# A change to a kernel

A Trainium2 kernel in Tile. Each change is traced through the code before it is run; then its result is given, and at the end why.

## The inputs

From the reference program:

~~~python
D_MODEL = 1024
BATCH = 1
SEQ = 256
DEPTH = 2
GRID_W = 64
CTX_LEN = 256
EPS = 1e-6
F32 = jnp.float32
MLA_HEADS = 8
MLA_NOPE = 64
MLA_ROPE = 32
MLA_V = 64
MLA_Q_LORA = 256
MLA_KV_LORA = 128
ROPE_NF = MLA_ROPE // 4
ROPE_BASE = 10000.0
Q_BLOCK = 128
HY_CH = 512
HY_ORDER = 2
HY_BANDS = 16
HY_EMB_DIM = 1 + 2 * HY_BANDS
HY_FILTER_WIDTH = 64
HY_SIN_FREQ = 1.0
HY_DECAY_TARGET = 1e-2
HY_FAST_DECAY = 0.3
HY_SLOW_DECAY = 1.5
HY_MIN_DECAY = math.log(HY_DECAY_TARGET) / HY_SLOW_DECAY
HY_MAX_DECAY = math.log(HY_DECAY_TARGET) / HY_FAST_DECAY
AB_IN = MLA_Q_LORA + MLA_KV_LORA + MLA_ROPE + (HY_ORDER + 1) * HY_CH
AB_OUT = MLA_HEADS * MLA_V + HY_CH
HG_EXPAND = 128
HG_HEADS = D_MODEL // HG_EXPAND
HG_WIDTH = HG_HEADS * HG_EXPAND
HG_CHUNK = 64
FFN_HIDDEN = 2816
N_EVEN = (DEPTH + 1) // 2
N_ODD = DEPTH // 2
kernel_name = 'hybrid_mla_hyena_hgrn2_prefix_dit'
~~~

The reference program's inputs, by name, type and shape:

~~~text
x: float32 [1, 256, 1024]
c: float32 [1, 1024]
ctx: float32 [1, 256, 1024]
c_ctx: float32 [1024]
mod_w: float32 [2, 1024, 6144]
mod_b: float32 [2, 6144]
norm1_g: float32 [2, 1024]
norm2_g: float32 [2, 1024]
ffn_w_up: float32 [2, 1024, 5632]
ffn_conv_w: float32 [2, 3, 5632]
ffn_conv_b: float32 [2, 5632]
ffn_w_down: float32 [2, 2816, 1024]
ab_w_in: float32 [1, 1024, 1952]
mla_q_norm_g: float32 [1, 256]
mla_w_q_b: float32 [1, 256, 768]
mla_kv_norm_g: float32 [1, 128]
mla_w_kv_b: float32 [1, 128, 1024]
hy_conv_w: float32 [1, 3, 1536]
hy_conv_b: float32 [1, 1536]
hy_w1: float32 [1, 33, 64]
hy_b1: float32 [1, 64]
hy_w2: float32 [1, 64, 64]
hy_b2: float32 [1, 64]
hy_w3: float32 [1, 64, 2048]
hy_bias: float32 [1, 2, 512]
ab_w_out: float32 [1, 1024, 1024]
hg_w_in: float32 [1, 1024, 5120]
hg_lb_logits: float32 [2, 2, 1024]
hg_norm_g: float32 [1, 128]
hg_w_out: float32 [1, 1024, 1024]
final_norm_g: float32 [1024]
~~~

## The kernel

This version passes the check below. Parts that the changes do not touch are left out, as marked.

~~~python
import math
from contextlib import ExitStack, contextmanager
import numpy as np
import concourse.bass as bass
import concourse.tile as tile
from concourse import mybir
F32 = mybir.dt.float32
F32R = mybir.dt.float32r
U8 = mybir.dt.uint8
AF = mybir.ActivationFunctionType
ALU = mybir.AluOpType
AX = mybir.AxisListType
PSUM = bass.MemoryType.PSUM
D = 1024
SEQ = 256
HID = 2816
NHB = HID // 128
EPS = 1e-6
# ... lines 19 to 29 stand in the diff
    for par in range(2):
        ang = 2.0 * np.pi * np.outer(2 * tp + par, f) / 512.0
        mats += [np.cos(ang), np.sin(ang)]
    for par in range(2):
        ang = 2.0 * np.pi * np.outer(f, 2 * tp + par) / 512.0
        mats += [np.cos(ang) / 256.0, np.sin(ang) / 256.0]
    c["dft"] = np.stack(mats, axis=1).reshape(128, 8 * 128).astype(np.float32)
    order = np.concatenate([np.arange(0, 256, 2), np.arange(1, 256, 2)])
# ... lines 38 to 42 left out
    lo, hi = math.log(1e-2) / 1.5, math.log(1e-2) / 0.3
# ... lines 44 to 47 left out
    row = np.repeat(np.arange(rows), 64).astype(np.float32)
    col = np.tile(np.arange(64), rows).astype(np.float32)
# ... lines 50 to 54 left out
        for half in range(2):
# ... lines 56 to 70 left out
NC0 = 128
OFF = dict(zip([n for n, _ in COLS], np.cumsum([0] + [k for _, k in COLS]).tolist()))
def host(inputs):
# ... lines 74 to 76 left out
    src["cols0"], src["cols1"] = np.ascontiguousarray(cols[:, :NC0]), np.ascontiguousarray(cols[:, NC0:])
    hyp = np.zeros((64, 386), np.float32)
    hyp[:33, 0:256] = c.pop("zfeat")
    hyp[:33, 256:320] = inputs["hy_w1"][0]
    hyp[:, 320:384] = inputs["hy_w2"][0]
    hyp[:, 384] = inputs["hy_b1"][0]
    hyp[:, 385] = inputs["hy_b2"][0]
# ... lines 84 to 89 stand in the diff
        self.ctx = ctx
        P = lambda name, bufs, **k: ctx.enter_context(tc.tile_pool(name=name, bufs=bufs, **k))
        self.const = P("const", 1)
        self.wp = P("wp", 1)
        self.RB, self.HB = 2, 4
        self.modb = "sc"
    def pool(self, name, side="left"):
        return self.tc.tile_pool(name=name, bufs=1, side=side, reuse_waits="tile")
# ... lines 98 to 107 left out
    def bank(self, tag):
        return self.ps.tile([128, 512], F32, tag=tag, bufs=self.nbank[tag], name=tag)
    def mmps(self):
        return self.bank("mm")
    def tpps(self):
        return self.bank("tp")
# ... lines 114 to 122 stand in the diff
        k, n = v.shape[1], v.shape[2]
        hi = self.wp.tile([128, 1024], F32R, tag="hi", bufs=self.HB, name="hi")
        lo = self.wp.tile([128, 1024], F32R, tag="lo", bufs=self.HB, name="lo")
        hv = hi[:, : k * n].rearrange("p (k n) -> p k n", k=k)
        lv = lo[:, : k * n].rearrange("p (k n) -> p k n", k=k)
        nc.scalar.copy(hv, v)
        nc.vector.tensor_tensor(lv, v, hv.bitcast(F32), op=ALU.subtract)
        return hv, lv
    def mm3(self, ps, l, r, start, stop):
        mm = self.nc.tensor.matmul
        mm(ps, lhsT=l[0], rhs=r[0], start=start, stop=False)
        mm(ps, lhsT=l[0], rhs=r[1], start=False, stop=False)
        return mm(ps, lhsT=l[1], rhs=r[0], start=False, stop=stop)
# ... lines 136 to 141 left out
    def gemm_b(self, actf, kbs, tiles, W, wkb0, c0, n, evac, last=1, behind=()):
        acc = {t: self.mmps() for t in tiles}
# ... lines 144 to 147 left out
        for g in groups:
            parts = []
            with self.after(behind if g is not groups[0] else ()):
                for c, m in g:
                    raw = self.load_raw(W, wkb0 + c, m, c0, n)
# ... lines 153 to 155 left out
            for t in tiles:
                with self.after(behind if t >= 2 else ()):
                    for s, e, (h, l) in parts:
                        for k in range(e):
                            kk = s + k
                            self.mm3(acc[t][:, :n], actf(kbs[kk], t), (h[:, k, :], l[:, k, :]), kk == 0, kk == nk - 1)
        for t in tiles:
            evac(t, acc[t])
    def setup(self):
        nc, A, const = self.nc, self.A, self.const
        ncol = sum(k for _, k in COLS)
# ... lines 167 to 254 stand in the diff
        return ss
    def modulate(self, pool, xns, s, layer, which, kps=range(4)):
        nc = self.nc
        for kp in kps:
            tp = self.tpps()
            for b in range(2):
                for i in range(2):
                    k = 2 * kp + b
                    nc.tensor.transpose(tp[:, b * 256 + i * 128 : b * 256 + i * 128 + 128],
                                        xns[i][:, k * 128 : k * 128 + 128], self.ident)
            h = pool.tile([128, 2, 256], F32, tag="hm", bufs=2, name="hm")
            for b in range(2):
# ... lines 267 to 273 stand in the diff
            dve = nc.vector.tensor_tensor(lo, h, hi.bitcast(F32), op=ALU.subtract)
        self.anchors = [act.ins, dve.ins]
    @contextmanager
    def after(self, anchors):
        with ExitStack() as st:
            for a in anchors:
                st.enter_context(self.tc.issue_after(a))
            yield
# ... lines 282 to 285 left out
    def resid(self, pool, G, sss=None):
        nc = self.nc
        def mk(c):
            def evac(t, ps):
                tmp = pool.tile([128, 512], F32, tag="rtmp", bufs=2, name="rtmp")
# ... lines 291 to 297 left out
    def act_t(self, kb, t):
        return self.ah[:, kb, t * 128 : t * 128 + 128], self.al[:, kb, t * 128 : t * 128 + 128]
    def conv3(self, y, ps, nseq, w, b):
        nc = self.nc
        nc.scalar.activation(y, ps, AF.Identity, scale=w[1], bias=b)
        yv = y.rearrange("p (s t) -> p s t", s=nseq)
# ... lines 304 to 314 stand in the diff
        gl = gpool.tile([128, pmax, ntok], F32R, name="gl")
# ... lines 316 to 324 stand in the diff
                    for b in (b0, b0 + 1):
# ... lines 326 to 332 stand in the diff
                            for k in range(8):
                                self.mm3(ps[b, kind][:, c], (h[:, k, :], l[:, k, :]),
                                         (self.ah[:, k, c], self.al[:, k, c]), k == 0, k == 7)
                        if sp == spl - 1:
                            ys = []
                            for kind in range(2):
                                y = pool.tile([128, ntok], F32, tag=f"y{kind}", bufs=2, name="y")
# ... lines 340 to 344 left out
                            nc.gpsimd.tensor_tensor(ys[1], ys[0], ys[1], op=ALU.mult)
                            nc.scalar.copy(gh[:, b - p0, :], ys[1])
                            nc.vector.tensor_tensor(gl[:, b - p0, :], ys[1], gh[:, b - p0, :].bitcast(F32), op=ALU.subtract)
                if fillers:
                    fillers.pop(0)()
            gt = lambda kb, t: (gh[:, kb, t * 128 : t * 128 + 128], gl[:, kb, t * 128 : t * 128 + 128])
            mkres = self.resid(gpool, G, sss if p1 == NHB else None)
# ... lines 352 to 357 stand in the diff
        C1, C2, C3 = 6.28125, 0.0019350051879882812, 3.019916e-07
        MAGIC = 12582912.0
        a = pool.tile([64, n], F32, tag="sa", bufs=1, name="sa")
        k = pool.tile([64, n], F32, tag="sk", bufs=1, name="sk")
        nc.vector.tensor_scalar(a, ps, bias, None, op0=ALU.add)
        nc.vector.tensor_scalar(k, a, 1.0 / (2.0 * math.pi), MAGIC, op0=ALU.mult, op1=ALU.add)
        nc.vector.tensor_scalar(k, k, -MAGIC, None, op0=ALU.add)
        for c in (C1, C2, C3):
            nc.vector.scalar_tensor_tensor(a, k, -c, a, op0=ALU.mult, op1=ALU.add)
        nc.vector.tensor_scalar(a, a, 3.1415925, -3.1415925, op0=ALU.min, op1=ALU.max)
        nc.scalar.activation(out, a, AF.Sin)
# ... lines 369 to 387 stand in the diff
        self.win = tmp.tile([128, 2, 512], F32, name="win")
        nc.sync.dma_start(out=self.win.rearrange("p a b -> p (a b)"), in_=A["win"])
        self.dft = sp.tile([128, 8, 128], F32, name="dft")
        nc.sync.dma_start(out=self.dft.rearrange("p a b -> p (a b)"), in_=A["dft"])
        self.K = [None, None]
    def spec_order(self, o, kp, tmp):
        nc, A = self.nc, self.A
        a2, w3 = self.spec_in
        win = self.win
        self.K[o] = kp.tile([128, 4, 512], F32, name=f"kspec{o}")
        pm = []
        for par in range(2):
            hf = tmp.tile([128, 512], F32, tag="hf", bufs=1, name="hf")
            hb = tmp.tile([128, 512], F32, tag="hb", bufs=1, name="hb")
            for d, h in ((0, hf), (1, hb)):
                pp = self.mmps()
                nc.tensor.matmul(pp, lhsT=a2[:, par * 128 : par * 128 + 128],
# ... lines 405 to 414 stand in the diff
            nc.gpsimd.tensor_tensor(m, hf, hb, op=ALU.subtract)
            pm.append((p, m))
        for ri in range(2):
# ... lines 418 to 420 left out
            es = tmp.tile([128, 512], F32, tag="es", bufs=1, name="es")
# ... lines 422 to 424 left out
    def long_conv(self, pool, src, s, o, hf, evac):
        nc = self.nc
        tp = self.bank("cv")
# ... lines 428 to 442 left out
        K = self.K[o]
# ... lines 444 to 458 left out
        ps = self.bank("cv")
        pv = ps.rearrange("p (c r t) -> p c r t", c=2, r=2)
# ... lines 461 to 475 left out
    def tok(self, t):
        return slice(t * 128, t * 128 + 128)
    def mla_z(self, pool, behind):
        nc, A = self.nc, self.A
        zq = [None] * 4
        ss = pool.tile([128, 8], F32, name="mss")
        sq = pool.tile([128, 256], F32, name="msq")
# ... lines 483 to 491 left out
        nc, A = self.nc, self.A
        zq, ss = self.zq, self.mss
# ... lines 494 to 509 left out
        tp = self.tpps()
        for t in range(4):
            nc.tensor.transpose(tp[:96, self.tok(t)], zq[t][:, 320:416], self.ident)
        self.kt = [mp.tile([96, 512], F32, name=f"kt{i}") for i in range(3)]
# ... lines 514 to 529 left out
        nc, A = self.nc, self.A
        raw = pool.tile([128, 640], F32, tag="hraw", bufs=1, name="hraw")
# ... lines 532 to 537 left out
        nc.vector.tensor_tensor(l, raw, h.bitcast(F32), op=ALU.subtract)
        self.hw = (h, l)
    def mla_head(self, pool, h):
# ... lines 541 to 543 left out
        ps = self.bank("sc")
# ... lines 545 to 552 left out
        ps = self.bank("sc")
# ... lines 554 to 561 left out
        for t in range(4):
# ... lines 563 to 574 left out
            dst = (ptx if t < 2 else ptc)[:, :, (t % 2) * 128 : (t % 2) * 128 + 128]
            nc.vector.tensor_copy(dst, tp[:, :n].rearrange("p (j c) -> p j c", c=128))
        self.pt[h % 2] = (ptx, ptc)
    def mla_pv(self, b, direct):
        nc = self.nc
        po = self.bank("po")
# ... lines 581 to 592 left out
    def mla_out(self, b, src=None):
# ... lines 594 to 597 left out
    def hy_proj(self, vx, c, behind=()):
        nc, A = self.nc, self.A
        raw = self.load_raw(A["ab_w_in"][0], 0, 8, 416 + c * 256, 256)
# ... lines 601 to 614 left out
    def layer0(self):
        nc, A, tc = self.nc, self.A, self.tc
        with ExitStack() as lc:
            sp = lc.enter_context(self.pool("hysp"))
            vrx = ExitStack()
            with self.banks("start", mm=4, tp=2, sc=2):
                hctx, rctx = ExitStack(), ExitStack()
                k0 = rctx.enter_context(self.pool("k0", "right"))
                s2x = ExitStack()
# ... lines 624 to 647 stand in the diff
                second = self.anchors
# ... lines 649 to 656 stand in the diff
                vx = [vxp.tile([128, 4, 512], F32, tag=f"vx{i}", bufs=1, name=f"vx{i}") for i in range(2)]
                hp = hctx.enter_context(self.pool("hyc"))
                mctx = ExitStack()
                mp = mctx.enter_context(self.pool("mla"))
            with self.banks("attn", mm=2, sc=2, cv=2, tp=1, po=1):
# ... lines 662 to 669 stand in the diff
                def conv2(s, hf):
                    def ev(pv):
                        x2 = self.conv_dst(vx[2], s, hf)
                        nc.vector.tensor_tensor(x2, pv, x2, op=ALU.mult)
                    self.long_conv(hp, vx[1], s, 1, hf, ev)
                def hy(c):
                    if c == 4:
                        rctx.close()
                        vx.append(vxp.tile([128, 4, 512], F32, tag="vx0", bufs=1, name="vx2"))
                        self.modp, self.MB = vrx.enter_context(self.pool("modab", "right")), 2
                        self.modb = "mm"
                    self.hy_proj(vx, c)
# ... lines 682 to 693 stand in the diff
                        hi = self.ah[:, 4 + 2 * hf : 6 + 2 * hf, s * 256 : s * 256 + 256]
                        lo = self.al[:, 4 + 2 * hf : 6 + 2 * hf, s * 256 : s * 256 + 256]
                        nc.scalar.copy(hi, z)
                        nc.gpsimd.tensor_tensor(lo, z, hi.bitcast(F32), op=ALU.subtract)
                mctx.close()
                hctx.close()
            with self.banks("conv", mm=4, sc=2, tp=2), self.pool("abo") as hp, self.pool("g1") as g1p:
# ... lines 701 to 708 stand in the diff
                    for c in range(2):
                        self.gemm_half(kb0, A["ab_w_out"][0], c, mk(c))
        with self.banks("ffn0", mm=5, tp=2, sc=1):
            with self.pool("n2", "right") as np_:
                self.norm_mod(np_, sss, (0, 1), 0, 1)
# ... lines 714 to 725 stand in the diff
    def gemm_half(self, kb0, W, c, evac):
        raw = self.load_raw(W, kb0, 4, c * 512, 512)
        w = [self.split_w(raw[:, s : s + 2, :]) for s in (0, 2)]
# ... lines 729 to 739 left out
    def lower_bounds(self, pool):
        nc = self.nc
        lg = self.cv("hg_lb_logits", 0, 32).rearrange("p (d r) -> p d r", d=2)
        m = pool.tile([128, 16], F32, name="lbm")
        e = pool.tile([128, 2, 16], F32, name="lbe")
        self.lb = self.const.tile([128, 16], F32, name="lb")
        self.omlb = self.const.tile([128, 16], F32, name="omlb")
        nc.vector.tensor_tensor(m, lg[:, 0, :], lg[:, 1, :], op=ALU.max)
        for d in range(2):
            nc.vector.tensor_tensor(e[:, d, :], lg[:, d, :], m, op=ALU.subtract)
        nc.scalar.activation(e, e, AF.Exp)
        nc.vector.tensor_tensor(m, e[:, 0, :], e[:, 1, :], op=ALU.add)
        nc.vector.reciprocal(m, m)
        for d in range(2):
            nc.vector.tensor_tensor(e[:, d, :], e[:, d, :], m, op=ALU.mult)
        nc.vector.tensor_tensor(self.lb, e[:, 0, :], e[:, 1, :], op=ALU.add)
        nc.vector.tensor_tensor(self.lb, self.lb, e[:, 0, :], op=ALU.subtract)
        nc.vector.tensor_scalar(self.omlb, self.lb, -1.0, 1.0, op0=ALU.mult, op1=ALU.add)
    def gla_proj(self, pool, hp):
        nc, A = self.nc, self.A
        W = A["hg_w_in"][0]
        pq = self.mmps()
        raw = self.load_raw(W, 0, 8, hp * 256, 256)
# ... lines 763 to 772 left out
        K = pool.tile([128, 2, 2, 512], F32, tag="gK", bufs=2, name="gK")
# ... lines 774 to 788 left out
    def gla_chain(self, pool, q, F, K):
        nc = self.nc
        Q = pool.tile([128, 2, 2, 256], F32, tag="gQ", bufs=2, name="gQ")
# ... lines 792 to 816 left out
        for lv in range(8):
# ... lines 818 to 832 left out
            elif lv < 7:
                if lv == 5:
                    pa = self.bank("ga")
                    pv = pa.rearrange("p (j c) -> p j c", j=4)
# ... lines 837 to 848 left out
                if lv == 6:
                    att = pool.tile([128, 4, 128], F32, tag="gatt", bufs=2, name="gatt")
                    nc.scalar.copy(att.rearrange("p a b -> p (a b)"), pa)
            else:
# ... lines 853 to 856 left out
                X = pool.tile([128, 4, 128], F32, tag="gX", bufs=2, name="gX")
# ... lines 858 to 864 left out
            for d in range(2):
                kv = self.fap(Kf, d * 1024 + ko + (0 if d == 0 else b), kd)
                tv = self.fap(Tf, d * tstep + to + (1 if d == 0 else 0), td)
                nc.vector.tensor_tensor(kv, kv, tv, op=ALU.mult)
            npair = 256 // (2 * b)
            for d in range(2):
                off = (1 - d) * 512 + (b if d == 0 else 0)
                qv = self.fap(Qf, off, [[256, 2], [2 * b, npair], [1, b]])
# ... lines 873 to 896 stand in the diff
            vc = slice(hd * 128, hd * 128 + 128)
            for t in range(2):
                j = 2 * i + t
                o = po[:, self.tok(j)]
                mm = nc.tensor.matmul
                mm(o, lhsT=att[:, j, :], rhs=self.vi[:, t, vc], start=True, stop=False)
# ... lines 903 to 912 stand in the diff
        tp = self.tpps()
        for j in range(4):
            nc.tensor.transpose(tp[:, self.tok(j)], os_[:, j, :], self.ident)
        nc.scalar.mul(self.oT[:, 2 * hp : 2 * hp + 2, :], tp.rearrange("p (a b) -> p a b", a=2), self.cv("hg_norm_g", 0))
    def layer1(self):
        nc, A = self.nc, self.A
        W = A["hg_w_in"][0]
        with self.banks("hg", mm=4, ga=2, tp=2):
# ... lines 921 to 927 stand in the diff
                nc.vector.tensor_copy(self.mask.rearrange("p a b -> p (a b)"), mraw[:, :160])
                self.vi = hg.tile([128, 4, D], F32, name="vi")
                self.oT = hg.tile([128, 8, 256], F32, name="oT")
                def values(c):
                    def evac(t, ps):
                        nc.scalar.copy(self.vi[:, t, c * 512 : c * 512 + 512], ps)
                    self.gemm_b(self.act_t, list(range(8)), [0, 1, 2, 3], W, 0, 3 * D + c * 512, 512, evac)
                def gate(c):
                    raw = self.load_raw(W, 0, 8, 4 * D + c * 256, 256)
                    ps = self.mmps()
                    for i in range(2):
                        h, l = self.split_w(raw[:, :, i * 128 : i * 128 + 128])
                        for k in range(8):
                            self.mm3(ps[:, i * 256 : i * 256 + 256], (h[:, k, :], l[:, k, :]),
                                     (self.ah[:, k, :256], self.al[:, k, :256]), k == 0, k == 7)
                    sg = hg.tile([128, 512], F32, tag=f"sg{c}", bufs=1, name="sg")
                    nc.scalar.activation(sg, ps, AF.Sigmoid)
                    nc.vector.tensor_tensor(sg, sg, ps, op=ALU.mult)
                    return sg
                def gated(c, sg):
                    sv = sg.rearrange("p (a b) -> p a b", a=2)
                    nc.vector.tensor_tensor(sv, sv, self.oT[:, 2 * c : 2 * c + 2, :], op=ALU.mult)
                    hi, lo = self.ah[:, 2 * c : 2 * c + 2, 256:512], self.al[:, 2 * c : 2 * c + 2, 256:512]
                    nc.scalar.copy(hi, sv)
                    nc.vector.tensor_tensor(lo, sv, hi.bitcast(F32), op=ALU.subtract)
                def part_out(acc, k0, k1):
                    for kb in range(k0, k1, 2):
                        raw = self.load_raw(A["hg_w_out"][0], kb, 2, 0, D)
                        w = [self.split_w(raw[:, i : i + 1, :]) for i in range(2)]
                        order = [(i, j) for i in range(2) for j in (0, 2, 1, 3)]
                        if kb == 6:
                            order = [(i, j + c) for j in (0, 1) for c in (0, 2) for i in range(2)]
                        for i, j in order:
# ... lines 961 to 968 stand in the diff
                    self.gla_out(gp, 0, *ch)
                    ch = self.gla_chain(gp, *pr)
                    pr = self.gla_proj(gp, 2)
                    self.gla_out(gp, 1, *ch)
                    ch2 = self.gla_chain(gp, *pr)
# ... lines 974 to 1015 stand in the diff
                    r = self.rstd(fp, s1, 1, D, "rs")
                    for c in range(2):
                        xs = self.x[:, t, c * 512 : c * 512 + 512]
                        nc.vector.scalar_tensor_tensor(xs, xs, r, fg[:, c * 512 : c * 512 + 512], op0=ALU.mult, op1=ALU.mult)
                        nc.sync.dma_start(out=self.out[t * 128 : t * 128 + 128, c * 512 : c * 512 + 512], in_=xs)
    def run(self):
        self.XN = 4
        self.PT = 2
# ... lines 1024 to 1032 stand in the diff
def build(tc, A, out):
    with ExitStack() as ctx:
        Kern(ctx, tc, A, out).run()
_INS = ["x", "ctx", "mod_w", "mod_b", "ffn_w_up", "ffn_w_down", "ab_w_in", "mla_w_q_b", "mla_w_kv_b", "hy_w3", "hy_bias",
        "ab_w_out", "hg_w_in", "hg_w_out", "final_norm_g"]
def kernel(**inputs):
# ... lines 1039 to 1041 left out
    arrays, A = {}, {}
    for name, a in host(inputs).items():
        arrays[f"in_{name}_dram"] = a
        A[name] = nc.dram_tensor(f"in_{name}_dram", a.shape, mybir.dt.from_np(a.dtype), kind="ExternalInput").ap()
# ... lines 1046 to 1050 left out
~~~

## The check

Each version is built for the chip and then run in the instruction-level simulator with its race detector on. The run must end, and the outputs must be finite and agree with the reference within bounds. A version can fail by a data race, a semaphore race, a deadlock, NaN or inf, wrong values, a read of memory that it has not written, or a refusal by the build. The simulator fills memory that was never written with NaN and refuses most reads of bytes that still belong to an earlier tile. Tile gives a tile its slot at its first write; tiles of one tag take their slots in the order in which the code first writes them, while other ready work may be reordered; a deadlock over slots is found when the kernel is built.

## Change 1, to the kernel above

~~~diff
--- before.py
+++ after.py
@@ -19,11 +19,6 @@
 def constants():
     c = {}
     c["ident"] = np.eye(128, dtype=np.float32)
-    selb = np.zeros((128, 2, 128), np.float32)
-    for j in range(4):
-        for s in range(2):
-            selb[32 * j + s, s, :] = 1.0
-    c["selb"] = selb.reshape(128, 256)
     f = np.arange(128) + 0.5
     tp = np.arange(128)
     mats = []
@@ -84,6 +79,7 @@
     src["hyp"] = hyp
     src.update(c)
     return src
+GSB = 2
 class Kern:
     def __init__(self, ctx, tc, A, out):
         self.tc, self.nc, self.A, self.out = tc, tc.nc, A, out
@@ -114,9 +110,10 @@
     def load_raw(self, W, kb0, nkb, c0, n):
         raw = self.wp.tile([128, 2048], F32, tag="raw", bufs=self.RB, name="raw")
         v = raw[:, : nkb * n].rearrange("p (k n) -> p k n", k=nkb)
-        self.nc.sync.dma_start(
+        dma = self.nc.sync.dma_start(
             out=v, in_=W[kb0 * 128 : (kb0 + nkb) * 128, c0 : c0 + n].rearrange("(k p) n -> p k n", p=128)
         )
+        self.raw_dma = dma.ins
         return v
     def split_w(self, v):
         nc = self.nc
@@ -167,88 +164,108 @@
         self.colt = const.tile([128, ncol], F32, name="col")
         nc.sync.dma_start(out=self.colt[:, :NC0], in_=A["cols0"])
         self.ident = const.tile([128, 128], F32, name="ident")
-        nc.scalar.dma_start(out=self.ident, in_=A["ident"])
         self.mhalf = const.tile([128, 16], F32, name="mhalf")
         nc.vector.memset(self.mhalf, -0.5)
+        self.identr = const.tile([128, 128], F32R, name="identr")
+        self.ah = const.tile([128, 8, 512], F32R, name="ah")
+        self.al = const.tile([128, 8, 512], F32R, name="al")
         self.cs = const.tile([128, 8, 32], F32, name="cs")
         nc.vector.memset(self.cs, 0.0)
-        self.bt = [const.tile([128, 512], F32, name=f"bt{i}") for i in range(2)]
-        for i in range(2):
-            nc.vector.memset(self.bt[i], 0.0)
-        self.bti = 0
-        self.ah = const.tile([128, 8, 512], F32R, name="ah")
-        self.al = const.tile([128, 8, 512], F32R, name="al")
-        self.modc = const.tile([128, 2, 4, 8, 2], F32, name="modc")
+        self.modc = const.tile([128, 2, 6, 8, 2], F32, name="modc")
         self.scal = const.tile([128, 2, 2, 8, 2], F32, name="scal")
     def cv(self, name, i, n=1):
         o = OFF[name] + i
         return self.colt[:, o : o + n]
-    def mod_chunk(self, layer, part, half, G=None, seqs=(0, 1)):
-        self.mod_finish(self.mod_row(layer, part, half), layer, part, half, G, seqs)
-    def mod_row(self, layer, part, half, tag="modrow"):
-        nc, A = self.nc, self.A
+    def mod_chunk(self, layer, part, half):
+        self.mod_finish(self.mod_row(layer, part, half), layer, part, half)
+    def mod_row(self, layer, part, half):
+        nc = self.nc
         c0 = part * D + half * 512
-        gate = part in (2, 5)
-        if gate:
-            bt = self.bt[self.bti]
-            self.bti ^= 1
-            bsrc = A["mod_b"][layer : layer + 1, c0 : c0 + 512]
-            nc.scalar.dma_start(out=bt[0:1, :], in_=bsrc)
-            nc.scalar.dma_start(out=bt[1:2, :], in_=bsrc)
         ps = self.bank(self.modb)
-        W = A["mod_w"][layer]
-        raws = []
-        if self.MB == 0:
-            for h in range(2):
-                raw = self.load_raw(W, 4 * h, 4, c0, 512)
-                raws += [raw[:, 0:2, :], raw[:, 2:4, :]]
-        for h in range(4 if self.MB else 0):
+        W = self.A["mod_w"][layer]
+        ops = []
+        for h in range(4):
             raw = self.modp.tile([128, 2, 512], F32, tag="mraw", bufs=self.MB, name="mraw")
             self.mod_dma = nc.sync.dma_start(out=raw, in_=W[h * 256 : h * 256 + 256, c0 : c0 + 512].rearrange("(k p) n -> p k n", p=128)).ins
-            raws.append(raw)
-        for kb in range(8):
-            j = kb % 4
-            pe = nc.tensor.matmul(ps[32 * j : 32 * j + 32, :], lhsT=self.cs[:, kb, :], rhs=raws[kb // 2][:, kb % 2, :],
-                                  start=(kb < 4), stop=(kb >= 4), tile_position=(0, 32 * j))
+            ops += [(self.cs[:, 2 * h + k, :], raw[:, k, :]) for k in range(2)]
+        for n, (l, r) in enumerate(ops):
+            j = n % 4
+            pe = nc.tensor.matmul(ps[32 * j : 32 * j + 32, :], lhsT=l, rhs=r, start=(n < 4), stop=(n >= len(ops) - 4),
+                                  tile_position=(0, 32 * j))
         self.mod_pe = pe.ins
-        row = self.modp.tile([128, 512], F32, tag=tag, bufs=2 if tag == "grow" else 1, name="modrow")
-        if gate:
-            nc.vector.tensor_tensor(row, ps, bt, op=ALU.add)
-        else:
-            nc.scalar.copy(row, ps)
+        row = self.modp.tile([128, 512], F32, tag="modrow", bufs=1, name="modrow")
+        nc.scalar.copy(row, ps)
         return row
-    def mod_finish(self, row, layer, part, half, G=None, seqs=(0, 1)):
-        nc = self.nc
-        if part in (2, 5):
-            for s in seqs:
-                pg = self.bank(self.modb)
-                nc.tensor.matmul(pg, lhsT=self.selb[:, s, :], rhs=row, start=True, stop=True)
-                nc.scalar.copy(G[:, s, half * 512 : half * 512 + 512], pg)
-        else:
-            pi = {0: 0, 1: 1, 3: 2, 4: 3}[part]
+    def mod_finish(self, row, layer, part, half):
+        nc = self.nc
+        pc = self.bank(self.modb)
+        for b in range(4):
+            pe = nc.tensor.transpose(pc[:, self.tok(b)], row[:, self.tok(b)], self.ident)
+        self.mod_pe = pe.ins
+        dst = self.modc[:, layer, part, half * 4 : half * 4 + 4, :]
+        bias = self.cv("mod_b", layer * 48 + part * 8 + half * 4, 4).unsqueeze(2).broadcast_to((128, 4, 2))
+        nc.vector.tensor_reduce(dst, pc.rearrange("p (b j r) -> p b r j", b=4, j=4)[:, :, 0:2, :], axis=AX.X, op=ALU.add)
+        nc.vector.tensor_tensor(dst, dst, bias, op=ALU.add)
+        if part in (1, 4):
+            gname = "norm1_g" if part == 1 else "norm2_g"
+            gc = self.cv(gname, layer * 8 + half * 4, 4).unsqueeze(2).broadcast_to((128, 4, 2))
+            sc = self.scal[:, layer, part // 3, half * 4 : half * 4 + 4, :]
+            nc.vector.scalar_tensor_tensor(sc, dst, 1.0, gc, op0=ALU.add, op1=ALU.mult)
+    def mod_vec(self, layer, part, half, seqs):
+        nc = self.nc
+        c0 = part * D + half * 512
+        W = self.A["mod_w"][layer]
+        acc = [self.modp.tile([128, 512], F32, tag="macc", bufs=2, name="macc") for s in seqs]
+        for h in range(4):
+            raw = self.modp.tile([128, 2, 512], F32, tag="mraw", bufs=self.MB, name="mraw")
+            nc.sync.dma_start(out=raw, in_=W[h * 256 : h * 256 + 256, c0 : c0 + 512].rearrange("(k p) n -> p k n", p=128))
+            for k in range(2):
+                for s in seqs:
+                    c, w = self.cs[:, 2 * h + k, s : s + 1], raw[:, k, :]
+                    if h == 0 and k == 0:
+                        nc.vector.tensor_scalar(acc[s], w, c, None, op0=ALU.mult)
+                    else:
+                        nc.vector.scalar_tensor_tensor(acc[s], w, c, acc[s], op0=ALU.mult, op1=ALU.add)
+        for s in seqs:
             pc = self.bank(self.modb)
             for b in range(4):
-                nc.tensor.transpose(pc[:, self.tok(b)], row[:, self.tok(b)], self.ident)
-            dst = self.modc[:, layer, pi, half * 4 : half * 4 + 4, :]
-            nc.vector.tensor_reduce(dst, pc.rearrange("p (b j r) -> p b r j", b=4, j=4)[:, :, 0:2, :], axis=AX.X, op=ALU.add)
-            bias = self.cv("mod_b", layer * 48 + part * 8 + half * 4, 4).unsqueeze(2).broadcast_to((128, 4, 2))
-            nc.gpsimd.tensor_tensor(dst, dst, bias, op=ALU.add)
-            if pi in (1, 3):
-                gname = "norm1_g" if pi == 1 else "norm2_g"
-                gc = self.cv(gname, layer * 8 + half * 4, 4).unsqueeze(2).broadcast_to((128, 4, 2))
-                sc = self.scal[:, layer, pi // 2, half * 4 : half * 4 + 4, :]
-                nc.gpsimd.tensor_scalar(sc, dst, 1.0, None, op0=ALU.add)
-                nc.gpsimd.tensor_tensor(sc, sc, gc, op=ALU.mult)
+                nc.tensor.transpose(pc[:, self.tok(b)], acc[s][:, self.tok(b)], self.ident)
+            dst = self.modc[:, layer, part, half * 4 : half * 4 + 4, s]
+            nc.vector.tensor_reduce(dst, pc.rearrange("p (b r) -> p b r", b=4), axis=AX.X, op=ALU.add)
+            nc.vector.tensor_tensor(dst, dst, self.cv("mod_b", layer * 48 + part * 8 + half * 4, 4), op=ALU.add)
+            if part in (1, 4):
+                gc = self.cv("norm1_g" if part == 1 else "norm2_g", layer * 8 + half * 4, 4)
+                nc.vector.scalar_tensor_tensor(self.scal[:, layer, part // 3, half * 4 : half * 4 + 4, s], dst, 1.0, gc,
+                                               op0=ALU.add, op1=ALU.mult)
+    def gate_rows(self, pool, G, layer, part, seqs):
+        nc = self.nc
+        g = self.modc[:, layer, part, :, :]
+        hi = pool.tile([128, 8, 2], F32R, tag="ghi", bufs=1, name="ghi")
+        lo = pool.tile([128, 8, 2], F32R, tag="glo", bufs=1, name="glo")
+        nc.vector.tensor_copy(hi, g)
+        nc.vector.tensor_tensor(lo, g, hi.bitcast(F32), op=ALU.subtract)
+        for s in seqs:
+            for c in range(2):
+                pg = self.bank(self.modb)
+                for k in range(4):
+                    for x in (hi, lo):
+                        col = x[:, 4 * c + k, s : s + 1].broadcast_to((128, 128))
+                        nc.tensor.matmul(pg[:, self.tok(k)], lhsT=col, rhs=self.identr, start=(x is hi), stop=(x is lo))
+                nc.scalar.copy(G[:, s, c * 512 : c * 512 + 512], pg)
     def square(self, pool, ss, t, c):
         sq = pool.tile([128, 512], F32, tag="sq", bufs=2, name="sq")
-        self.nc.scalar.activation(sq, self.x[:, t, c * 512 : c * 512 + 512], AF.Square, accum_out=ss[:, c : c + 1])
+        act = self.nc.scalar.activation(sq, self.x[:, t, c * 512 : c * 512 + 512], AF.Square, accum_out=ss[:, c : c + 1])
+        self.sq_act = act.ins
     def normed(self, pool, ss, t, inplace=False):
         nc = self.nc
         s1 = pool.tile([128, 1], F32, tag="s1", bufs=4, name="s1")
         nc.gpsimd.tensor_tensor(s1, ss[:, 0:1], ss[:, 1:2], op=ALU.add)
         r = self.rstd(pool, s1, 1, D, "rs")
         xn = self.x[:, t, :] if inplace else pool.tile([128, D], F32, tag="xn", bufs=self.XN, name="xn")
-        nc.vector.tensor_scalar(xn, self.x[:, t, :], r, None, op0=ALU.mult)
+        if inplace:
+            nc.scalar.mul(xn, self.x[:, t, :], r)
+        else:
+            self.xn_dve = nc.vector.tensor_scalar(xn, self.x[:, t, :], r, None, op0=ALU.mult).ins
         return xn
     def new_ss(self):
         ss = self.const.tile([128, 2], F32, tag="ss", bufs=8, name="ss")
@@ -267,7 +284,7 @@
                 k = 2 * kp + b
                 act = nc.scalar.activation(h[:, b, :], tp[:, b * 256 : b * 256 + 256], AF.Identity,
                                      scale=self.scal[:, layer, which, k, s : s + 1],
-                                     bias=self.modc[:, layer, 2 * which, k, s : s + 1])
+                                     bias=self.modc[:, layer, 3 * which, k, s : s + 1])
             hi = self.ah[:, 2 * kp : 2 * kp + 2, s * 256 : s * 256 + 256]
             lo = self.al[:, 2 * kp : 2 * kp + 2, s * 256 : s * 256 + 256]
             nc.vector.tensor_copy(hi, h)
@@ -304,11 +321,17 @@
         pv = ps.rearrange("p (s t) -> p s t", s=nseq)
         nc.vector.scalar_tensor_tensor(yv[:, :, 1:], pv[:, :, : SEQ - 1], w[0], yv[:, :, 1:], op0=ALU.mult, op1=ALU.add)
         nc.vector.scalar_tensor_tensor(yv[:, :, : SEQ - 1], pv[:, :, 1:], w[2], yv[:, :, : SEQ - 1], op0=ALU.mult, op1=ALU.add)
-    def ffn(self, pool, gpool, layer, nseq, G, fillers, sss):
+    def ffn_load(self, layer, b0):
+        W = self.A["ffn_w_up"][layer]
+        return [self.load_raw(W, 0, 8, kind * HID + b0 * 128, 256) for kind in range(2)]
+    def ffn_first(self, layer):
+        raws = self.ffn_load(layer, 0)
+        return raws, {(0, kind): self.split_w(raws[kind][:, :, :128]) for kind in range(2)}
+    def ffn(self, pool, gpool, layer, nseq, G, fillers, sss, first=None, behind=()):
         nc, A = self.nc, self.A
         ntok = nseq * 256
         tiles = list(range(2 * nseq))
-        W, Wd = A["ffn_w_up"][layer], A["ffn_w_down"][layer]
+        Wd = A["ffn_w_down"][layer]
         parts = [(0, 12), (12, 22)] if nseq == 2 else [(0, 22)]
         pmax = max(b - a for a, b in parts)
         gh = gpool.tile([128, pmax, ntok], F32R, name="gh")
@@ -316,9 +339,8 @@
         cw = lambda tap, blk: self.cv("ffn_conv_w", (layer * 3 + tap) * 44 + blk)
         for p0, p1 in parts:
             for b0 in range(p0, p1, 2):
-                rg = self.load_raw(W, 0, 8, b0 * 128, 256)
-                rv = self.load_raw(W, 0, 8, HID + b0 * 128, 256)
-                wt, ps = {}, {}
+                (rg, rv), wt = first if first and b0 == 0 else (self.ffn_load(layer, b0), {})
+                ps = {}
                 spl = 2 if (b0 == 0 and nseq == 2) else 1
                 w = ntok // spl
                 for sp in range(spl):
@@ -326,7 +348,9 @@
                         o = (b - b0) * 128
                         for kind, r in ((0, rg), (1, rv)):
                             if sp == 0:
-                                wt[b, kind] = self.split_w(r[:, :, o : o + 128])
+                                if (b, kind) not in wt:
+                                    with self.after(behind if b0 == 0 else ()):
+                                        wt[b, kind] = self.split_w(r[:, :, o : o + 128])
                                 ps[b, kind] = self.mmps()
                             h, l = wt[b, kind]
                             c = slice(sp * w, sp * w + w)
@@ -352,6 +376,8 @@
             for c in range(2):
                 self.gemm_b(gt, list(range(p1 - p0)), tiles, Wd, p0, c * 512, 512, mkres(c),
                             last=2 if (c == 1 and p1 == NHB) else 1)
+                if fillers:
+                    fillers.pop(0)()
     def sin_reduced(self, pool, out, ps, bias):
         nc = self.nc
         n = ps.shape[1]
@@ -369,19 +395,27 @@
     def spec_features(self, tmp):
         nc, A = self.nc, self.A
         hyp = tmp.tile([64, 386], F32, name="hyp")
-        nc.scalar.dma_start(out=hyp, in_=A["hyp"])
+        nc.sync.dma_start(out=hyp, in_=A["hyp"])
         z, w1, w2 = hyp[:33, 0:256], hyp[:33, 256:320], hyp[:, 320:384]
         b1, b2 = hyp[:, 384:385], hyp[:, 385:386]
-        w3 = tmp.tile([64, 2048], F32, name="hw3")
-        nc.sync.dma_start(out=w3, in_=A["hy_w3"][0])
+        w3 = tmp.tile([65, 2048], F32, name="hw3")
+        nc.gpsimd.memset(w3[64:65, :], 0.0)
+        nc.sync.dma_start(out=w3[:64, :], in_=A["hy_w3"][0])
+        nc.sync.dma_start(out=w3[64:65, :].rearrange("p (o d c) -> p o d c", o=2, d=2)[:, :, 0, :], in_=A["hy_bias"])
         a1 = tmp.tile([64, 256], F32, name="a1")
-        a2 = tmp.tile([64, 256], F32, name="a2")
+        a2 = tmp.tile([65, 256], F32, name="a2")
+        nc.gpsimd.memset(a2[64:65, :], 0.0)
+        nc.gpsimd.memset(a2[64:65, 0:1], 1.0)
         ps = self.tpps()
         nc.tensor.matmul(ps[:64, :256], lhsT=w1, rhs=z, start=True, stop=True)
         self.sin_reduced(tmp, a1, ps[:64, :256], b1)
         ps = self.tpps()
         nc.tensor.matmul(ps[:64, :256], lhsT=w2, rhs=a1, start=True, stop=True)
-        self.sin_reduced(tmp, a2, ps[:64, :256], b2)
+        self.sin_reduced(tmp, a2[:64, :], ps[:64, :256], b2)
+        ps = self.tpps()
+        for _ in range(5):
+            nc.tensor.matmul(ps[:, :256], lhsT=self.cs[:, 0:4, :], rhs=self.cs[:, :, :], start=True, stop=True)
+        nc.sync.dma_start(out=self.ident, in_=A["ident"])
         self.spec_in = (a2, w3)
     def spec_tables(self, sp, tmp):
         nc, A = self.nc, self.A
@@ -405,10 +439,7 @@
                                  rhs=w3[:, (2 * o + d) * 512 : (2 * o + d + 1) * 512], start=True, stop=True)
                 nc.vector.tensor_tensor(h, pp, win[:, par, :], op=ALU.mult)
             if par == 0:
-                dd = tmp.tile([1, 512], F32, tag="dd", bufs=1, name="dd")
-                nc.scalar.dma_start(out=dd, in_=A["hy_bias"][0, o : o + 1, :])
-                nc.vector.memset(hb[0:1, :], 0.0)
-                nc.vector.tensor_tensor(hf[0:1, :], hf[0:1, :], dd, op=ALU.add)
+                nc.gpsimd.memset(hb[0:1, :], 0.0)
             p = tmp.tile([128, 512], F32, tag="hp", bufs=2, name="hp")
             m = tmp.tile([128, 512], F32, tag="hmn", bufs=2, name="hmn")
             nc.vector.tensor_tensor(p, hf, hb, op=ALU.add)
@@ -624,24 +655,25 @@
                 s2 = s2x.enter_context(self.pool("spec"))
                 with self.pool("n1", "right") as np_, self.pool("start", "right") as st:
                     self.modp, self.MB = st, 8
+                    self.spec_features(s2)
                     nc.scalar.activation(self.cs[:, :, 0], self.cv("c", 0, 8), AF.Silu)
                     nc.scalar.activation(self.cs[:, :, 1], self.cv("c_ctx", 0, 8), AF.Silu)
-                    self.spec_features(s2)
                     self.spec_tables(sp, s2)
                     self.spec_order(0, k0, s2)
                     self.spec_order(1, sp, s2)
+                    self.mod_chunk(0, 0, 0)
                     self.load_x()
+                    self.mod_chunk(0, 1, 0)
                     sss = [self.new_ss() for _ in range(4)]
                     for t in range(4):
                         for c in range(2):
                             self.square(np_, sss[t], t, c)
                     xns = [self.normed(np_, sss[t], t, True) for t in range(4)]
-                    self.mod_chunk(0, 0, 0)
-                    self.mod_chunk(0, 1, 0)
+                    rowc = self.mod_row(0, 0, 1)
                     for s in range(2):
                         self.modulate(np_, xns[2 * s : 2 * s + 2], s, 0, 0, kps=(0, 1))
                     first = self.anchors
-                    self.mod_chunk(0, 0, 1)
+                    self.mod_finish(rowc, 0, 0, 1)
                     self.mod_chunk(0, 1, 1)
                     for s in range(2):
                         self.modulate(np_, xns[2 * s : 2 * s + 2], s, 0, 0, kps=(2, 3))
@@ -649,8 +681,10 @@
                 m1x = ExitStack()
                 m1 = m1x.enter_context(self.pool("mla1", "right"))
                 self.rope_t = sp.tile([96, 2, 256], F32, name="rope_t")
-                nc.gpsimd.dma_start(out=self.rope_t[64:96].rearrange("p a b -> p (a b)"), in_=A["rope"])
-                nc.gpsimd.dma_start(out=self.colt[:, NC0:], in_=A["cols1"])
+                with self.after([self.mod_dma]):
+                    nc.sync.dma_start(out=self.rope_t[64:96].rearrange("p a b -> p (a b)"), in_=A["rope"])
+                    nc.sync.dma_start(out=self.colt[:, NC0:], in_=A["cols1"])
+                nc.gpsimd.tensor_copy(self.identr, self.ident)
                 self.mla_z(m1, first + [self.mod_dma, self.mod_pe])
                 s2x.close()
                 vxp = lc.enter_context(self.pool("vx"))
@@ -662,8 +696,7 @@
                 self.hy_proj(vx, 0, second)
                 self.hy_proj(vx, 1)
                 self.mla_first(mp, m1)
-                self.selb = self.const.tile([128, 2, 128], F32, name="selb")
-                nc.gpsimd.dma_start(out=self.selb.rearrange("p a b -> p (a b)"), in_=A["selb"])
+                self.lower_bounds(m1)
                 m1x.close()
                 def conv1(s, hf):
                     self.long_conv(hp, vx[0], s, 0, hf, lambda pv: nc.scalar.copy(self.conv_dst(vx[0], s, hf), pv))
@@ -682,12 +715,10 @@
                 def prod(hf):
                     x1, y1 = vx[1][:, 2 * hf : 2 * hf + 2, :], vx[0][:, 2 * hf : 2 * hf + 2, :]
                     nc.gpsimd.tensor_tensor(x1, x1, y1, op=ALU.mult)
-                self.grow = []
                 with self.pool("mla2") as m2:
                     for op, *a in self.ORDER:
                         {"H": lambda h: self.mla_head(m2, h), "c1": conv1, "c2": conv2, "hy": hy, "pr": prod,
-                         "pv": self.mla_pv, "mo": self.mla_out, "mod": self.mod_chunk,
-                         "g1": lambda h: self.grow.append(self.mod_row(0, 2, h, "grow"))}[op](*a)
+                         "pv": self.mla_pv, "mo": self.mla_out, "mod": self.mod_chunk}[op](*a)
                 for hf in range(2):
                     for s in range(2):
                         z = vx[2][:, 2 * hf : 2 * hf + 2, s * 256 : s * 256 + 256]
@@ -701,8 +732,7 @@
                 G = g1p.tile([128, 2, D], F32, name="G1")
                 self.modb = "sc"
                 self.load_x()
-                for h in range(2):
-                    self.mod_finish(self.grow[h], 0, 2, h, G)
+                self.gate_rows(g1p, G, 0, 2, (0, 1))
                 vrx.close()
                 sss = [self.new_ss() for _ in range(4)]
                 for kb0, mk in ((4, self.resid(hp, G)), (0, self.resid(hp, G, sss))):
@@ -714,12 +744,10 @@
             with self.pool("ffn0") as fp, self.pool("ffn0g") as fg:
                 self.modp, self.MB = fp, 4
                 G = fg.tile([128, 2, D], F32, name="G2")
-                fl = [lambda h=h: self.mod_chunk(0, 5, h, G=G) for h in range(2)]
-                for part in (0, 1, 3, 4):
-                    for h in range(2):
-                        if (part, h) in self.EARLY:
-                            continue
-                        fl.append(lambda p=part, h=h: self.mod_chunk(1, p, h))
+                fl = [lambda h=h: self.mod_chunk(0, 5, h) for h in range(2)]
+                fl += [lambda p=p, h=h: self.mod_vec(1, p, h, (0, 1) if p < 2 else (0,)) for p in range(6) for h in range(2)]
+                h1 = fl[1]
+                fl[1] = lambda: (h1(), self.gate_rows(fg, G, 0, 5, (0, 1)))
                 self.sss = [self.new_ss() for _ in range(4)]
                 self.ffn(fp, fg, 0, 2, G, fl, self.sss)
                 assert not fl
@@ -873,24 +901,27 @@
                 tq = self.fap(Tf, d * tstep + (0 if d == 0 else 1), [[512 // b, 2], [2, npair], [0, b]])
                 nc.gpsimd.tensor_tensor(qv, qv, tq, op=ALU.mult)
         return att, X, Q, K
-    def gla_out(self, pool, hp, att, X, Q, K):
-        nc = self.nc
-        tmp = lambda name: pool.tile([128, 4, 128], F32, tag="gkt", bufs=2, name=name)
+    def gla_state(self, pool, hp, K):
+        nc = self.nc
         pS = self.bank("ga")
         for i in range(2):
             tp = self.tpps()
             for d in range(2):
                 for t in range(2):
                     nc.tensor.transpose(tp[:, self.tok(2 * d + t)], K[:, d, i, 256 + t * 128 : 384 + t * 128], self.ident)
-            kt = tmp("gkt")
+            kt = pool.tile([128, 4, 128], F32, tag="gkt", bufs=2, name="gkt")
             nc.scalar.copy(kt.rearrange("p a b -> p (a b)"), tp)
             hd = 2 * hp + i
             for d in range(2):
                 for t in range(2):
                     nc.tensor.matmul(pS[:, self.tok(2 * i + d)], lhsT=kt[:, 2 * d + t, :],
                                      rhs=self.vi[:, 2 + t, hd * 128 : hd * 128 + 128], start=(t == 0), stop=(t == 1))
-        S = tmp("gS")
+        S = pool.tile([128, 4, 128], F32, tag="gS", bufs=GSB, name="gS")
         nc.scalar.copy(S.rearrange("p a b -> p (a b)"), pS)
+        return S
+    def gla_out(self, pool, hp, att, X, Q, K, S=None):
+        nc = self.nc
+        S = self.gla_state(pool, hp, K) if S is None else S
         po = self.bank("ga")
         for i in range(2):
             hd = 2 * hp + i
@@ -903,10 +934,10 @@
                 mm(o, lhsT=X[:, 2 * i + 1 - t, :], rhs=self.vi[:, 1 - t, vc], start=False, stop=False)
                 mm(o, lhsT=Q[:, 1, i, self.tok(t)], rhs=S[:, 2 * i, :], start=False, stop=False)
                 mm(o, lhsT=Q[:, 0, i, self.tok(t)], rhs=S[:, 2 * i + 1, :], start=False, stop=True)
-        os_, sq = tmp("gos"), tmp("gsq")
+        os_ = pool.tile([128, 4, 128], F32, tag="gos", bufs=1, name="gos")
         ss = pool.tile([128, 4], F32, tag="gss", bufs=2, name="gss")
         for j in range(4):
-            nc.scalar.activation(sq[:, j, :], po[:, self.tok(j)], AF.Square, accum_out=ss[:, j : j + 1])
+            nc.scalar.activation(os_[:, j, :], po[:, self.tok(j)], AF.Square, accum_out=ss[:, j : j + 1])
         r = self.rstd(pool, ss, 4, 128, "gr")
         nc.vector.tensor_tensor(os_, po.rearrange("p (a b) -> p a b", a=4), r.unsqueeze(2).broadcast_to((128, 4, 128)),
                                 op=ALU.mult)
@@ -921,7 +952,6 @@
             with self.pool("n3") as np_:
                 self.norm_mod(np_, self.sss, (0, 1), 1, 0)
             with self.pool("hg") as hg:
-                self.lower_bounds(hg)
                 self.mask = hg.tile([128, 5, 32], U8, name="mask")
                 mraw = self.wp.tile([128, 2048], F32, tag="raw", bufs=self.RB, name="raw")
                 nc.sync.dma_start(out=mraw[:, :160], in_=A["mask"])
@@ -961,8 +991,11 @@
                             c = slice(j // 2 * 512, j // 2 * 512 + 512)
                             (h, l), k = w[i], kb + i
                             self.mm3(acc[j], self.act_t(k, j % 2 + 2), (h[:, 0, c], l[:, 0, c]), k == 0, k == 7)
+                self.modb = "ga"
+                G = hg.tile([128, 1, D], F32, name="G3")
                 with self.pool("gla") as gp:
                     pr = self.gla_proj(gp, 0)
+                    self.gate_rows(hg, G, 1, 2, (0,))
                     ch = self.gla_chain(gp, *pr)
                     values(0)
                     pr = self.gla_proj(gp, 1)
@@ -974,42 +1007,34 @@
                     pr = self.gla_proj(gp, 3)
                     ch3 = self.gla_chain(gp, *pr)
                     values(1)
-                    self.gla_out(gp, 2, *ch2)
-                    self.modp, self.MB, self.modb = hg, 0, "mm"
-                    G = hg.tile([128, 1, D], F32, name="G3")
-                    sgs = []
-                    for c in range(4):
-                        sgs.append(gate(c))
-                        if c % 2 == 1:
-                            self.mod_chunk(1, 2, c // 2, G=G, seqs=(0,))
+                    S = [self.gla_state(gp, 2, ch2[3]), self.gla_state(gp, 3, ch3[3])]
+                    self.gla_out(gp, 2, *ch2, S[0])
+                    sgs = [gate(c) for c in range(4)]
                     for c in range(3):
                         gated(c, sgs[c])
                     acc = [self.mmps() for _ in range(4)]
-                    self.gla_out(gp, 3, *ch3)
+                    self.gla_out(gp, 3, *ch3, S[1])
                     gated(3, sgs[3])
                     part_out(acc, 0, 6)
                     part_out(acc, 6, 8)
                 with self.pool("hgo") as hgo:
                     sss = [self.new_ss() for _ in range(2)]
                     mk = self.resid(hgo, G, sss)
-                    g4x = ExitStack()
-                    g4 = g4x.enter_context(self.pool("g4", "right"))
-                    G = g4.tile([128, 1, D], F32, name="G4")
                     for j in (0, 2, 1, 3):
                         mk(j // 2)(j % 2, acc[j])
-                    self.modb = "ga"
-                    with self.pool("m4", "right") as self.modp:
-                        self.MB = 4
-                        for h in range(2):
-                            self.mod_chunk(1, 5, h, G=G, seqs=(0,))
+                    first = self.ffn_first(1)
         with self.banks("hgo", mm=5, tp=2):
             with self.pool("n4") as np_:
                 self.norm_mod(np_, sss, (0,), 1, 1)
-            with g4x, self.pool("ffn1") as fp:
+            self.modb = "tp"
+            with self.pool("ffn1") as fp:
+                G = fp.tile([128, 1, D], F32, name="G4")
                 fg = fp.tile([128, D], F32, name="fg")
                 nc.scalar.dma_start(out=fg, in_=A["final_norm_g"].partition_broadcast(128))
                 sss = [self.new_ss() for _ in range(2)]
-                self.ffn(fp, fp, 1, 1, G, [], sss)
+                self.modb = "tp"
+                fl = [lambda: self.gate_rows(fp, G, 1, 5, (0,))]
+                self.ffn(fp, fp, 1, 1, G, fl, sss, first, (self.sq_act, self.xn_dve))
                 for t in range(2):
                     s1 = fp.tile([128, 1], F32, tag="s1", bufs=2, name="s1")
                     nc.gpsimd.tensor_tensor(s1, sss[t][:, 0:1], sss[t][:, 1:2], op=ALU.add)
@@ -1024,9 +1049,8 @@
         self.pt = [None, None]
         self.ORDER = [("H", 0), ("c1", 0, 0), ("hy", 2), ("H", 1), ("pv", 0, False), ("c1", 1, 0), ("pr", 0), ("H", 2), ("c1", 0, 1), ("hy", 3),
                       ("H", 3), ("pv", 1, False), ("c1", 1, 1), ("pr", 1), ("hy", 4), ("H", 4), ("c2", 0, 0), ("mod", 0, 3, 0), ("H", 5),
-                      ("hy", 5), ("pv", 2, True), ("c2", 1, 0), ("mo", 0), ("mo", 1), ("H", 6), ("c2", 0, 1), ("mod", 0, 3, 1), ("g1", 0),
-                      ("c2", 1, 1), ("H", 7), ("g1", 1), ("pv", 3, True), ("mod", 0, 4, 0), ("mod", 0, 4, 1)]
-        self.EARLY = [a[2:] for a in self.ORDER if a[0] == "mod" and a[1] == 1]
+                      ("hy", 5), ("pv", 2, True), ("c2", 1, 0), ("mo", 0), ("mo", 1), ("H", 6), ("c2", 0, 1), ("mod", 0, 3, 1), ("mod", 0, 2, 0),
+                      ("c2", 1, 1), ("H", 7), ("mod", 0, 2, 1), ("pv", 3, True), ("mod", 0, 4, 0), ("mod", 0, 4, 1)]
         self.setup()
         self.layer0()
         self.layer1()
~~~

### Trace

1. The diff, hunk by hunk.
- `selb` leaves the constants. `GSB = 2` is added. `load_raw` records `raw_dma`.
- `setup`: the `ident` load moves out. `identr` (F32R) is new. `bt` goes. `modc` grows from 4 to 6 parts, `[128, 2, 6, 8, 2]`.
- `mod_row`/`mod_finish` have no gate branch. `mod_vec` (vector products, tag `macc`) and `gate_rows` (`ghi`, `glo`, matmuls with `identr`) are new.
- `square` and `normed` record instructions; the in-place norm moves to ScalarE. `modulate` uses index `3 * which`.
- `ffn` takes `first` and `behind`, and pops a filler after each `gemm_b`.
- `spec_features`: `a2` and `w3` get a 65th row, five scratch matmuls are added, and `ident` is loaded there. `spec_order` drops the `dd` add.
- Layer 0: order of work, side loads behind `mod_dma`, `lower_bounds(m1)`, gate rows from `modc`, 14 fillers.
- Layer 1: `gla_state` is split out with tag `gS`, `gos` has one buffer, G3 and G4 come from `gate_rows`, and `ffn_first` is called early. `ORDER` runs part 2 as `mod`.

2. Loads against reads of `ident`. The load is now `nc.sync.dma_start(out=self.ident, in_=A["ident"])` at the end of `spec_features`. That call precedes `spec_tables`, the first `mod_chunk` and every printed transpose. `identr` is written by `nc.gpsimd.tensor_copy(self.identr, self.ident)` before `mla_z`, and its first reader is `gate_rows` in the conv phase. GpSimd touches SBUF only here. Written before read in both cases.

3. The 65th row. `w3[64:65, :]` is zeroed, then the DMA fills `[:, :, 0, :]` of `(o d c)`: offsets 0–511 and 1024–1535, which `(2 * o + d) * 512` selects for d=0. `a2[64:65]` is zero except column 0. Rows 0–63 come from `sin_reduced(tmp, a2[:64, :], ...)`. The contraction is therefore 65 with every byte written. The bias reaches only par 0, row 0, d=0, as before, but is now multiplied by `win[0, 0, :]`. The window's values are in left-out lines, so whether that factor is 1 is not printed. No finding rests on it.

4. The five scratch matmuls: `self.cs[:, 0:4, :]` gives 128 columns and `self.cs[:, :, :]` 256. `nc.vector.memset(self.cs, 0.0)` wrote all of it, and the result is not read. The Silu writes now follow in code; Tile orders that write after the reads.

5. Layer 0 modulation. `mod_row` makes eight products; n=0..3 start and n=4..7 stop, on strips j=n%4. `mod_finish` writes `dst` of shape `[128, 4, 2]`, so both sequences. Trace of parts: 0 and 1 in the start phase, 3, 2 and 4 in `ORDER`, 5 in the fillers, each with halves 0 and 1. Layer 0 of `modc` is fully written. `rowc` holds the single `modrow` slot only until `mod_finish(rowc, 0, 0, 1)`, and no other row is first written between them. No slot cycle there.

6. Fillers of layer 0: 2 + 12 = 14. Pops: blocks 0,2,..,10 give 6, the two `gemm_b` of part one give 2, blocks 12,..,20 give 5, two more `gemm_b` give 2: 15 chances, so `assert not fl` holds. The second pop runs `gate_rows` for G2, before the first `gemm_b` reads G2. `sc` has one bank, but each user copies or reduces its bank before the next is first written.

7. `mod_vec` by hand. p=0: seqs (0, 1), two `macc` tiles, first product by `tensor_scalar`, the next seven added. The transposes and the reduction over r give the sum over partitions. `dst` is `self.modc[:, layer, part, half * 4 : half * 4 + 4, s]`, four columns with step 2. p=1 is the same. p=2: seqs is `(0,)` from `(0, 1) if p < 2 else (0,)`, so only s=0 is written. p=5: the same. In layer 1, the bytes of `modc[:, 1, 2, :, 1]` and `modc[:, 1, 5, :, 1]` get no writer. Does anything read them?

8. `gate_rows(hg, G, 1, 2, (0,))` takes `g = self.modc[:, layer, part, :, :]`, which is `[128, 8, 2]`: sixteen values per partition, both sequences. It then runs `nc.vector.tensor_copy(hi, g)`, with no restriction to `seqs`, and `nc.vector.tensor_tensor(lo, g, hi.bitcast(F32), op=ALU.subtract)`. Eight of sixteen values per partition are the s=1 entries.

9. Could another line have written them? `modc` is allocated in `setup` by `const.tile([128, 2, 6, 8, 2], F32, name="modc")`, with no memset beside it; the memsets printed in `setup` are of `mhalf` and `cs`. `mod_finish` is called only with layer 0 in this version. `mod_vec` with p=2 writes s=0 alone. The `const` pool is open for the whole kernel, so no earlier tile in a printed line left data there. The copy therefore reads memory never written, filled with NaN by the simulator. The same read recurs for part 5.

10. Does the value reach the output? The matmul takes `x[:, 4 * c + k, s : s + 1]` with s=0, so the NaN columns of `hi` and `lo` stay unused. The final numbers would be finite. The read itself still happens on every schedule, and `hi` and `lo` receive NaN. The check names a read of unwritten memory as a failure in its own right.

11. The rest of `gate_rows`. The stationary operand is a `[128, 1]` column repeated 128 times; the moving one is `identr`, so each output row carries the gate vector. Column groups share a bank one after another: hi starts, lo stops, then the next k. The Trainium skill's PSUM page says a starting matmul clears bits and not data, so completed columns survive.

12. `gS` and `ga`. `S = [self.gla_state(gp, 2, ch2[3]), self.gla_state(gp, 3, ch3[3])]` holds two `gS` slots; those of hp 0 and 1 were last read in the earlier `gla_out` calls. With `GSB = 2` both fit. Each `pS` is copied out at once, so the two `ga` banks turn over. `os_` is scratch for the squares and then the result; the overwrite is a tracked dependency.

13. `ffn_first`: two `raw` slots (RB=2) and two of the four `hi`/`lo` slots. The norm between uses no printed `load_raw`. Block 0 then takes the remaining two `hi`/`lo` slots after `sq_act` and `xn_dve`, neither of which depends on these splits in printed lines. G4 is filled at the first pop, before `gemm_b`. `modb = "tp"` names an existing tag of that phase.

14. Weighing. The slot orders, filler counts and new loads close. The riskiest remaining doubt is whether the unused s=1 columns are reported as an unwritten read, as NaN on the way, or not at all. The read in `nc.vector.tensor_copy(hi, g)` for layer 1, part 2 is certain and is met before any other suspicion, so the forecast is a read of memory that was never written.

Verdict before the run: it reads memory that it has not written, or goes out of bounds (chance of passing: 27 in 100).

### Result

The version read memory that it had not written, or went out of bounds.

~~~text
RuntimeError: Attempt to read data for sbuf tensor modc_71 (id: 13) accessed memory that's partially uninitialized
~~~

## Trying a fix

Steps 7 to 9 found it: the message's `modc_71` is the `modc` tile, partly uninitialized because `mod_vec` leaves s=1 of layer 1, parts 2 and 5, unwritten, while `gate_rows` copies both sequences. Sizing `g`, `hi` and `lo` by `seqs` stops both reads at their source.

~~~diff
--- before.py
+++ after.py
@@ -240,7 +240,7 @@
     def gate_rows(self, pool, G, layer, part, seqs):
         nc = self.nc
-        g = self.modc[:, layer, part, :, :]
-        hi = pool.tile([128, 8, 2], F32R, tag="ghi", bufs=1, name="ghi")
-        lo = pool.tile([128, 8, 2], F32R, tag="glo", bufs=1, name="glo")
+        g = self.modc[:, layer, part, :, : len(seqs)]
+        hi = pool.tile([128, 8, len(seqs)], F32R, tag="ghi", bufs=1, name="ghi")
+        lo = pool.tile([128, 8, len(seqs)], F32R, tag="glo", bufs=1, name="glo")
         nc.vector.tensor_copy(hi, g)
         nc.vector.tensor_tensor(lo, g, hi.bitcast(F32), op=ALU.subtract)
~~~

Each printed call passes `(0, 1)` or `(0,)`, so a prefix of `len(seqs)` columns matches the later `s : s + 1`. Layer 1 now copies eight written values per partition, and layer 0 keeps sixteen. The tiles do not grow and no instruction is added, so space and slot order should hold. The main risk is a second fault that the stopped run hid in layer 1, such as the early feed-forward splits or the factor `win[0, 0, :]` on the bias. Chance of passing: 85 in 100.

The patched version passed the check.

The run confirms that no refused read is left and that the outputs agree within bounds; the patched version was not run on a chip. The patch cures the fault, adds no order and gives up no part of the change. It holds only for a prefix of the sequences, as `acc[s]` in `mod_vec` already does. The forecast's "hid in layer 1, such as" misplaces `win[0, 0, :]`: that factor acts in layer 0's `spec_order`.

## Why change 1 failed

The deciding rule comes from the check: a `tensor_copy`'s read of bytes never written is refused, whether or not their values are used later. Before the change the gates never went through `modc`: they came from a row plus `bt`, spread by `selb`. `modulate` read the shift parts one `s` at a time.

By the code, a chip would not be harmed by this read: the matmul selects `s : s + 1` with s=0, so the stale columns reach nothing.

The trace in hindsight. Steps 7 to 9 decided it and hold. The counts hold too: 14 fillers meet 15 chances to pop one, and `mod_finish` runs only for layer 0. Step 10's statement that `hi` and `lo` receive NaN did not come about, because the simulator refused the read. Step 3 left the window factor open in left-out lines; the patched version keeps that bias row, so the result is within the check's bounds, which does not show that the factor is 1. Step 14's doubt over how the unused columns are reported is settled by the message. Step 13 leaned on an unprinted `norm_mod`; the patched version passed with those early splits in place.

To carry over. When one helper serves calls with different index subsets, compare the full extent of its bulk read with what the producer writes for each subset, even if later instructions select only the written part.
